# A change to a kernel

A Trainium2 kernel in raw Bass. Each change is traced through the code before it is run; then its result is given, and at the end why.

## The inputs

From the reference program:

~~~python
D_MODEL = 1024
BATCH = 1
SEQ = 512
DEPTH = 2
N_META = 16
C_CONV = D_MODEL
CONV_K = 31
HEAD_DIM = 64
N_HEADS = D_MODEL // (2 * HEAD_DIM)
V_DIM = 2 * HEAD_DIM
Q_W = N_HEADS * 2 * HEAD_DIM
K_W = N_HEADS * 2 * HEAD_DIM
V_W = N_HEADS * V_DIM
GATE_W = 2 * D_MODEL
N_IN = 2 * C_CONV + Q_W + K_W + V_W + GATE_W
SPLITS = (2 * C_CONV, 2 * C_CONV + Q_W, 2 * C_CONV + Q_W + K_W, 2 * C_CONV + Q_W + K_W + V_W)
D_FF = 4 * D_MODEL
ROPE_THETA = 10000.0
BLOCK_Q = 128
NORM_EPS = 1e-6
SUBLN_EPS = 1e-5
kernel_name = 'hybrid_conformer_conv_diff_attn_gated'
_drawn_inputs = setup_inputs
def setup_inputs(seed: int = 0) -> dict:
    key = jax.random.key(seed)
    ks = jax.random.split(key, 20)
    f32 = jnp.float32
    nrm = lambda k, shape, s: jax.random.normal(k, shape, f32) * s
    return {
        'x': nrm(ks[0], (BATCH, SEQ, D_MODEL), 1.0),
        'meta_tokens': nrm(ks[1], (N_META, D_MODEL), 1.0),
        'norm_mix': 1.0 + nrm(ks[2], (DEPTH, D_MODEL), 0.02),
        'w_in': nrm(ks[3], (DEPTH, D_MODEL, N_IN), D_MODEL ** -0.5),
        'b_glu': nrm(ks[4], (DEPTH, 2 * C_CONV), 0.02),
        'conv_w': nrm(ks[5], (DEPTH, CONV_K, C_CONV), CONV_K ** -0.5),
        'conv_b': nrm(ks[6], (DEPTH, C_CONV), 0.02),
        'conv_ln_g': 1.0 + nrm(ks[7], (DEPTH, C_CONV), 0.02),
        'conv_ln_b': nrm(ks[8], (DEPTH, C_CONV), 0.02),
        'w_pw': nrm(ks[9], (DEPTH, C_CONV, D_MODEL), C_CONV ** -0.5),
        'b_pw': nrm(ks[10], (DEPTH, D_MODEL), 0.02),
        'q_norm': 1.0 + nrm(ks[11], (DEPTH, HEAD_DIM), 0.02),
        'k_norm': 1.0 + nrm(ks[12], (DEPTH, HEAD_DIM), 0.02),
        'lambdas': nrm(ks[13], (DEPTH, 4, HEAD_DIM), 0.1),
        'subln': 1.0 + nrm(ks[14], (DEPTH, V_DIM), 0.02),
        'w_o': nrm(ks[15], (DEPTH, D_MODEL, D_MODEL), D_MODEL ** -0.5),
        'norm_mlp': 1.0 + nrm(ks[16], (DEPTH, D_MODEL), 0.02),
        'w_up': nrm(ks[17], (DEPTH, D_MODEL, D_FF), D_MODEL ** -0.5),
        'w_down': nrm(ks[18], (DEPTH, D_FF, D_MODEL), 0.5 * D_FF ** -0.5),
    }
def setup_inputs(seed=0):
    import zlib
    import numpy as np
    out = dict(_drawn_inputs(seed))
    spreads = {}
    factors = {'norm_mix': 2.897,
     'b_glu': 5.955,
     'conv_b': 3.32,
     'conv_ln_g': 5.775,
     'conv_ln_b': 6.531,
     'b_pw': 3.861,
     'q_norm': 5.998,
     'k_norm': 7.381,
     'subln': 5.524,
     'norm_mlp': 3.897}
    for name, (base, spread) in spreads.items():
        noise = np.random.default_rng([zlib.crc32(name.encode()), seed]).standard_normal(out[name].shape)
        drawn = base * np.exp(spread * noise) if base else spread * noise
        out[name] = __import__('jax').numpy.asarray(drawn.astype(out[name].dtype))
    for name, factor in factors.items():
        out[name] = (out[name] * factor).astype(out[name].dtype)
    return out
~~~

## The kernel

This version passes the check below. Parts that the changes do not touch are left out, as marked.

~~~python
import math
from contextlib import ExitStack
import numpy as np
import concourse.bass as bass
from concourse import mybir
ACT = mybir.ActivationFunctionType
ALU = mybir.AluOpType
AX_X = mybir.AxisListType.X
F32 = mybir.dt.float32
F32R = mybir.dt.float32r
BF16 = mybir.dt.bfloat16
I32 = mybir.dt.int32
ds = bass.ds
P = 128
LAYERS = 2
D = 1024
NT = D // P
SEQ = 512
META = 16
T = META + SEQ
TAPS = 31
PAD = TAPS - 1
HEADS = 8
HD = 64
NORM_EPS = 1e-6
SUBLN_EPS = 1e-5
SCALE = HD ** -0.5
MASKED = -1e30
ROPE_THETA = 10000.0
TOK = [(0, META)] + [(META + P * i, P) for i in range(SEQ // P)]
NTOK = len(TOK)
SLAB = NT * 2 * P
N_GLU, N_QKV, N_GATE, N_PW, N_O, N_MLP = 8, 12, 8, 4, 4, 32
S_QKV = N_GLU
S_GATE = S_QKV + N_QKV
S_PW = S_GATE + N_GATE
S_O = S_PW + N_PW
S_MLP = S_O + N_O
SLABS = S_MLP + N_MLP
MLP_ORDER = [("up", 0), ("up", 1), ("down", 0), ("up", 2), ("down", 1), ("up", 3), ("down", 2), ("down", 3)]
A_GLU, A_GATE, A_PW, A_O, A_MLP = 0, 16, 32, 40, 48
A_TILES = A_MLP + 64
V_NMIX, V_NMLP, V_BA, V_BG, V_CB, V_LNG, V_LNB, V_BPW, V_SUB, V_CW = 0, 8, 16, 24, 32, 40, 48, 56, 64, 65
V_N = V_CW + NT * TAPS
R_COS, R_SIN, R_QN, R_KN, R_LAM = 0, NTOK * HD, 2 * NTOK * HD, 2 * NTOK * HD + HD, 2 * NTOK * HD + 2 * HD
R_N = R_LAM + 4 * HD
WIDTH = [META + P * i for i in range(NTOK)]
E_OFF = [1344, 1200, 928, 528, 0]
E_N = 1360
S_AT = {4: (0, 0), 3: (1, 0), 2: (2, 0), 1: (2, 272), 0: (2, 432)}
S_TAIL = (2, 416)
FRONT = 512
GROUPS = [[2, 1, 0, "tail"], [4], [3]]
DVE_PAIRS = 3
EARLY = 11
POOL_TILES = (2 * DVE_PAIRS, 2 * DVE_PAIRS + 1)
BLOCK = {(4, 1): 0, (4, 2): 1, (4, 3): 2, (4, 4): 3, (3, 1): 4, (3, 2): 5, (3, 3): 6, (1, 1): 7,
         (2, 1): 8, (2, 2): 9, (0, 0): 10, (1, 0): 11, (2, 0): 12, (3, 0): 13, (4, 0): 14}
ROUNDS = [[(4, 1), (4, 2), (4, 3), (4, 4)], [(3, 1), (3, 2), (3, 3), (1, 1)], [(2, 1), (2, 2), (0, 0)],
          [(1, 0), (2, 0), (3, 0), (4, 0)]]
def vector_evicts(hh):
    return hh % 2 == 1 or hh == HEADS - 2
class Count:
    def __init__(self, eng, sem):
        self.eng, self.sem, self.n, self.off, self.layer = eng, sem, 0, None, 0
    def value(self, back=0):
        return self.n - back if self.off is None else self.off + (self.n - back)
    def mark(self, ins):
        ins.then_inc(self.sem, 1)
        self.n += 1
    def link(self, ins, back=0):
        self.mark(ins)
        if self.off is not None or self.n > back:
            self.eng.wait_ge(self.sem, self.value(back))
    def enter(self, i, per, first=0):
        self.start, self.per, self.off = self.n, per, (i - first) * per
    def leave(self, turns):
        assert self.n - self.start == self.per, (self.n - self.start, self.per)
        self.n, self.off = self.start + turns * self.per, None
def announce(eng, ins, sem, value):
    ins.then_inc(sem, 1)
    eng.wait_ge(sem, value)
def turns(eng, n, body, chain=None, per=0, peel=False):
    if peel:
        body(0)
    first = int(peel)
    with eng.Fori(first, n) as i:
        if chain:
            chain.enter(i, per, first)
        body(i)
    if chain:
        chain.leave(n - first)
def span(layer):
    return (0, T, 2) if layer < LAYERS - 1 else (META, SEQ, 1)
def q_tiles(layer):
    return range(NTOK) if layer < LAYERS - 1 else range(1, NTOK)
def b_tiles(layer):
    return [("v", t) for t in range(NTOK)] + [("q", t) for t in q_tiles(layer)] + [("k", t) for t in range(NTOK)]
def b_before(layer, pair):
    per = [len(b_tiles(l)) for l in range(LAYERS)]
    return 4 * sum(per[:layer]) + pair * per[layer]
def b_of(layer, what):
    return NTOK if what == "v" else NTOK + len(q_tiles(layer)) + (NTOK if what == "k" else 0)
EARLY_GATES = 8
def schedule(layer, stage):
    h0, h1, pair = 2 * stage - 2, 2 * stage - 1, stage - 1
    s = lambda h, c: [("s", h, c), ("e", h, c)]
    late_pv, late_y = ([("pv", h0 - 1)], [("y", h0 - 1)]) if stage > 1 else ([], [])
    if stage == 4:
        gates = iter([("gate", k, half) for k in range(EARLY_GATES) for half in range(2)])
        g = lambda n: [next(gates) for _ in range(n)]
        return (late_pv + g(2) + [("q", pair)] + g(2) + late_y + [("k", pair, 0)] + g(1) + [("k", pair, 1)] + s(h0, 0) + g(1) + s(h0, 1) + g(2)
                + [("s", h1, 0)] + g(1) + [("t", h0, 0)] + g(1) + [("t", h0, 1), ("e", h1, 0)] + g(1) + [("pv", h0)] + s(h1, 1) + g(2)
                + [("y", h0)] + g(1) + [("t", h1, 0)] + g(1) + [("t", h1, 1), ("pv", h1)] + g(1) + [("y", h1)])
    after = {}
    if stage:
        after = {0: late_pv, 2: [("q", pair)], 3: late_y, 4: [("k", pair, 0)], 5: [("k", pair, 1)] + s(h0, 0), 6: s(h0, 1), 8: [("s", h1, 0)],
                 9: [("t", h0, 0)], 10: [("t", h0, 1), ("e", h1, 0)], 11: [("pv", h0)] + s(h1, 1), 14: [("t", h1, 0), ("t", h1, 1), ("y", h0)]}
    steps, n = [], len(b_tiles(layer))
    for j in range(n):
        steps.append(("tile", j))
        for k in after:
            if (k if k < 9 else k + n - 3 * NTOK) == j:
                steps += after[k]
    return steps
def transpose_rounds():
    order = []
    for layer in range(LAYERS):
        meta = layer < LAYERS - 1
        for stage in range(5):
            for what, x, *part in schedule(layer, stage):
                if what == "q":
                    order += [("q", layer, x, h) for h in range(2)]
                elif what == "k":
                    order += [("k", layer, x, 1)] if part[0] else [("meta", layer, x), ("k", layer, x, 0)]
                elif what == "t":
                    order += [("p", layer, x, 2 * part[0] + r) for r in range(2)]
                elif what == "pv" and meta:
                    order += [("o0", layer, x)]
                elif what == "y":
                    order += [("y", layer, x)] + ([("y0", layer, x)] if meta else [])
    return {name: n for n, name in enumerate(order)}
ROUND = transpose_rounds()
def build(nc, x_t, w_slabs, pvecs, rows_in, ident_in, mask_in, identb_in, out, h_spill):
    ctx = ExitStack()
    with ctx:
        sem = lambda name: ctx.enter_context(nc.semaphore(name))
        base = -(-nc.sbuf_base // 64) * 64
        def region(size):
            nonlocal base
            at, base = base, base + -(-size // 32) * 32
            return at
        def at(name, shape, dt, offset):
            return nc.alloc_sbuf_tensor_at(name, shape, dt, offset=offset)
        ROW = T * 4
        r_a, r_u, r_x, r_o = region(NT * ROW), region(2 * NT * ROW), region(NT * (T + PAD) * 4), region(NT * ROW)
# ... lines 157 to 179 left out
        e = at("e", [P, 2, E_N], F32, c); c += 2 * E_N * 4
        a_t = at("a_t", [P, 15, P], F32, c); c += 15 * P * 4
        es_eps = at("es_eps", [P, 2, 8], F32, c); c += 2 * 8 * 4
        q_new = at("q_new", [P, 4 * NTOK], F32, c); c += -(-4 * NTOK * 4 // 32) * 32
# ... lines 184 to 196 left out
        def small(name, shape, dt=F32):
            n = int(np.prod(shape[1:])) * (2 if dt == BF16 else 4)
            return at(name, shape, dt, region(n))
# ... lines 200 to 224 left out
        psum = ctx.enter_context(nc.psum_tensor("psum", [P, 8, 512], F32))
        S_BANK, T_BANK, PV_BANK = 2, 5, 7
# ... lines 227 to 232 left out
        a_full, b_full, s_full, t_full, pv_full = (sem(x) for x in ("a_full", "b_full", "s_full", "t_full", "pv_full"))
        st_full = sem("st_full")
        a_free, b_free, t_free = ([sem(f"{x}{k}") for k in range(2)] for x in ("a_free", "b_free", "t_free"))
# ... lines 236 to 254 left out
        def mid4(ap, n):
            return ap.rearrange("p t (o d) -> p t o d", o=1).to_broadcast([P, ap.shape[1], n, ap.shape[2]])
        def a_ps(layer, slot, full=False):
            lo, n, k = (0, T, 2) if full else span(layer)
            return psum[:, 2 * slot:2 * slot + k, 0:n // k]
        def row(ap, layer, full=False):
            lo, n, k = (0, T, 2) if full else span(layer)
            return ap[:, lo:lo + n].rearrange("p (a b) -> p a b", a=k)
        def rown(ap, i, layer, full=False):
            lo, n, k = (0, T, 2) if full else span(layer)
            return ap[:, ds(i, 1), lo:lo + n].rearrange("p o (a b) -> p (o a) b", a=k)
        def a_wait(eng, layer, slab, tile, k, col):
            if col == 0:
                eng.wait_ge(a_full, k + ((layer * A_TILES + tile) // 2 + 1))
            else:
                eng.wait_ge(w_used, k + (layer * SLABS + slab + 1))
        def a_read(layer, tile, k):
            return k + ((layer * A_TILES + tile) // 2 + 1)
        def b_read_wait(eng, n):
            for k in range(2):
                eng.wait_ge(b_free[k], (n + 1 - k) // 2)
        def round_wait(eng, n):
            for m in (n - 1, n):
                eng.wait_ge(t_free[m % 2], m // 2 + 1)
        def st_ps(layer, full=False):
            lo, n, k = (0, T, 2) if full else span(layer)
            return psum[:, T_BANK:T_BANK + k, 0:n // k]
        def conv_tap(layer, first, k, j):
            lo, n, _ = span(layer)
            w = pvec[:, ds(first * TAPS + (V_CW + j * TAPS + k), 1)]
            x = xg[:, ds(first + j, 1), lo + k:lo + k + n]
            acc = conv[:, ds(first + j, 1), lo:lo + n]
            if k == 0:
                return nc.vector.tensor_scalar(acc, x, w, pvec[:, ds(first + (V_CB + j), 1)], ALU.mult, ALU.add)
            return nc.vector.scalar_tensor_tensor(out=acc, in0=x, scalar=w, in1=acc, op0=ALU.mult, op1=ALU.add)
        def late_taps(chain):
            for first in range(0, 2 * DVE_PAIRS, 2):
                for k in range(EARLY, TAPS):
                    for j in range(2):
                        chain.link(conv_tap(chain.layer, first, k, j), back=0 if k == TAPS - 1 and j else 1)
                        yield
# ... lines 296 to 316 left out
            def split(b, nth, first=False):
                pool.wait_ge(w_landed[b], 16 * nth + 16)
                if not first:
                    pool.wait_ge(w_used, 2 * nth + (b - 1))
                nc.gpsimd.tensor_tensor(tick[:], ones[:, 0:1], ones[:, 0:1], ALU.mult)
                chain.link(nc.gpsimd.tensor_scalar(w_hi[:, b, :], w_raw[:, b, :], 1.0, 1.0, ALU.mult, ALU.mult))
                nc.gpsimd.tensor_tensor(w_lo[:, b, :], w_raw[:, b, :], w_hi[:, b, :], ALU.subtract).then_inc(w_ready, 1)
            def splits(first, last):
                with pool.Fori(0, last - first) as i:
                    chain.enter(i, 2)
                    for b in range(2):
                        split(b, i + first)
                chain.leave(last - first)
# ... lines 330 to 351 left out
            def turn(layer, pair, x):
                b_read_wait(pool, b_before(layer, pair) + b_of(layer, "qk"[x]))
                nth = (layer * 4 + pair) * 2 + x
                if nth:
                    pool.wait_ge(roped, nth)
                x4 = raw[:, x].rearrange("p t (g d) -> p t g d", d=HD)
                t4 = rtmp[:].rearrange("p t (g d) -> p t g d", d=HD)
                H2 = HD // 2
                nc.gpsimd.tensor_tensor(t4[:, :, :, 0:H2], x4[:, :, :, H2:HD], mid4(tabs[:, x, 1, :, 0:H2], 4), ALU.mult)
                nc.gpsimd.tensor_tensor(t4[:, :, :, H2:HD], x4[:, :, :, 0:H2], mid4(tabs[:, x, 1, :, H2:HD], 4), ALU.mult).then_inc(turned, 1)
# ... lines 362 to 383 left out
        def _(pe):
# ... lines 385 to 399 left out
                def body(i, hook=None):
                    for b in range(2):
                        pe.wait_ge(w_ready, i * 2 + (s0 + b + 1))
                        for col in range(2):
                            if n0 or b or not isinstance(i, int):
                                pe.wait_ge(a_free[col], i * 2 + (n0 // 2 + b))
                            last = a_tile(layer, col, b, col, src, full, ready if not (b or col) else None)
                            last.then_inc(w_used if col else a_full, 1)
                            if hook:
                                hook()
                                hook = None
# ... lines 411 to 415 left out
            def partition_sums(layer, ready, value, src, full=False, cols=False):
                lo, n, k = (0, T, 2) if full else span(layer)
                n //= k
                pe.wait_ge(ready, value)
                for j in range(k):
                    last = nc.tensor.matmul(psum[:, T_BANK + j, 0:n], ones[:], src[:, lo + j * n:lo + j * n + n], start=True, stop=True)
                if cols:
                    for t, (t0, tn) in enumerate(TOK):
                        last = nc.tensor.matmul(psum[0:tn, PV_BANK, 2 * t:2 * t + 2], src[:, t0:t0 + tn], ones[:, 0:2], start=True, stop=True)
                last.then_inc(st_full, 1)
            def b_tile(layer, n, b, t):
                t0, tn = TOK[t]
                if n >= 2:
                    pe.wait_ge(b_free[n % 2], n // 2)
                for kc in range(NT):
                    for m, (part, w) in enumerate([(0, w_hi), (1, w_hi), (0, w_lo)]):
                        last = nc.tensor.matmul(psum[0:tn, n % 2, 0:2 * P], u[:, part, kc, t0:t0 + tn], w[:, b, kc * 2 * P:(kc + 1) * 2 * P],
                                                start=(kc == 0 and m == 0), stop=(kc == NT - 1 and m == 2))
                last.then_inc(w_used if t == NTOK - 1 else b_full, 1)
            def t_round(name):
                n = ROUND[name]
                if n >= 2:
                    pe.wait_ge(t_free[n % 2], n // 2)
                return T_BANK + n % 2
            def scores(layer, hh, c):
                done = (layer * HEADS + hh) * 2 + c
                round_wait(pe, ROUND["k", layer, hh // 2, hh % 2])
                rows64 = slice(HD * c, HD * c + HD)
                def unit(i, k0, k1, bank, at0, m0):
                    t0, tn = TOK[i]
                    o = psum[0:tn, S_BANK + bank, at0:at0 + k1 - k0]
                    for m, (qp, kp) in enumerate([(0, 0), (0, 1), (1, 0)]):
                        nc.tensor.matmul(o, qk[rows64, 0, hh % 2, qp, t0:t0 + tn], qk[rows64, 1, hh % 2, kp, k0:k1], start=(m == 0), stop=False)
                    dk = min(k1, WIDTH[i]) - max(k0, t0)
                    d0 = at0 + max(k0, t0) - k0
                    return nc.tensor.matmul(psum[0:tn, S_BANK + bank, d0:d0 + dk], identb[0:tn, 0:tn], maskb[0:tn, m0:m0 + dk], start=False, stop=True)
# ... lines 452 to 460 left out
            def transposes(layer, hh, half):
                pe.wait_ge(p_ready, layer * HEADS + hh + 1)
                for r, blocks in list(enumerate(ROUNDS))[2 * half:2 * half + 2]:
                    bank = t_round(("p", layer, hh, r))
                    for k, (i, j) in enumerate(blocks):
                        if i not in q_tiles(layer):
                            continue
                        qn, (k0, kn) = TOK[i][1], TOK[j]
                        last = nc.tensor.transpose(psum[0:kn, bank, k * P:k * P + qn], e[0:qn, 0, E_OFF[i] + k0:E_OFF[i] + k0 + kn], ident[0:qn, 0:qn])
                    last.then_inc(t_full, 1)
            def values(layer, hh):
                g = layer * HEADS + hh
                round_wait(pe, ROUND["p", layer, hh, 3])
                b_read_wait(pe, b_before(layer, hh // 2) + b_of(layer, "v"))
                if g:
                    pe.wait_ge(y_ready, g)
                cut = slice(hh % 2 * P, hh % 2 * P + P)
                for i in range(1, NTOK):
                    for j in range(i + 1):
                        kn = TOK[j][1]
                        last = nc.tensor.matmul(psum[:, PV_BANK, (i - 1) * P:i * P], a_t[0:kn, BLOCK[i, j], :], v_sb[0:kn, hh // 2 % 2, j, cut],
                                                start=(j == 0), stop=(j == i))
                last.then_inc(pv_full, 1)
                if 0 in q_tiles(layer):
                    bank = t_round(("o0", layer, hh))
                    nc.tensor.matmul(psum[0:META, bank, 0:P], a_t[0:META, BLOCK[0, 0], 0:META], v_sb[0:META, hh // 2 % 2, 0, cut],
                                     start=True, stop=True).then_inc(t_full, 1)
            def y_transposes(layer, hh):
                pe.wait_ge(y_ready, layer * HEADS + hh + 1)
                bank = t_round(("y", layer, hh))
                for i in range(1, NTOK):
                    last = nc.tensor.transpose(psum[:, bank, (i - 1) * P:i * P], y[:, i, :], ident[:])
                last.then_inc(t_full, 1)
                if 0 in q_tiles(layer):
                    bank = t_round(("y0", layer, hh))
                    nc.tensor.transpose(psum[:, bank, 0:META], y[0:META, 0, :], ident[0:META, 0:META]).then_inc(t_full, 1)
            def qk_transposes(layer, pair, name, head):
                x = "qk".index(name)
                pe.wait_ge(roped, (layer * 4 + pair) * 2 + x + 1)
                if head == 0:
                    bank = t_round(("meta", layer, pair))
                    for y_ in range(0 if 0 in q_tiles(layer) else 1, 2):
                        for hh in range(2):
                            last = nc.tensor.transpose(psum[:, bank, (2 * y_ + hh) * META:(2 * y_ + hh + 1) * META],
                                                       raw[0:META, y_, 0, hh * P:hh * P + P], ident[0:META, 0:META])
                    last.then_inc(t_full, 1)
                for hh in range(2) if head is None else [head]:
                    bank = t_round((name, layer, pair, hh))
                    for t in range(1, NTOK):
                        last = nc.tensor.transpose(psum[:, bank, (t - 1) * P:t * P], raw[:, x, t, hh * P:hh * P + P], ident[:])
                    last.then_inc(t_full, 1)
            def early_gate(layer, k, half):
                slab, n = layer * SLABS + S_GATE + k // 2, layer * A_TILES + A_GATE + k
                if half == 0:
                    if k % 2 == 0:
                        pe.wait_ge(w_ready, slab + 1)
                    if k:
                        pe.wait_ge(a_free[(k - 1) % 2], (n - 1) // 2 + 1)
                    else:
                        b_read_wait(pe, b_before(layer, 4))
                last = a_tile(layer, 0, slab % 2, k % 2, u, blocks=range(half * NT // 2, (half + 1) * NT // 2))
                if half:
                    last.then_inc(w_used if k % 2 else a_full, 1)
            pe.wait_ge(const_ready, 1)
            pe.wait_ge(in_landed, 48)
            for layer in range(LAYERS):
# ... lines 527 to 530 left out
                for stage in range(5):
                    tiles, n = b_tiles(layer), b_before(layer, stage)
                    for step, x, *c in schedule(layer, stage):
# ... lines 534 to 548 left out
                        elif step == "y":
                            y_transposes(layer, x)
                pe.wait_ge(exp_done, (layer + 1) * HEADS * 2 * 3)
                pe.wait_ge(a_free[1], (layer * A_TILES + A_GATE + EARLY_GATES) // 2)
                round_wait(pe, max(n for name, n in ROUND.items() if name[1] == layer))
                partition_sums(layer, ln_ready, layer + 1, ln_sum)
                a_slabs(layer, S_GATE + 4, A_GATE + 8, 1, u, None)
# ... lines 556 to 567 left out
        def _(act):
            chain = Count(act, a_chain)
            link = chain.link
            def norm_tile(i, k, par, layer, gain, dst, full=False):
                if not (isinstance(k, int) and k < 2):
                    act.wait_ge(u_ready, k - 1)
                lo, n, _ = (0, T, 2) if full else span(layer)
                nc.scalar.activation(sq[:, par, lo:lo + n],
                                     h[:, ds(i, 1), lo:lo + n].rearrange("p o n -> p (o n)"), ACT.Square)
                nc.scalar.mul(dst[:, 0, ds(i, 1), lo:lo + n].rearrange("p o n -> p (o n)"),
                              h[:, ds(i, 1), lo:lo + n].rearrange("p o n -> p (o n)"), pvec[:, ds(gain + i, 1)]).then_inc(u_hi, 1)
            def b_evict(layer, pair, j, what, t):
# ... lines 580 to 586 left out
                if what == "v":
                    if pair == 0 and t == 0:
                        act.wait_ge(raw_clear, layer + 1)
                    if t == 0 and (layer or pair > 1):
                        act.wait_ge(pv_full, layer * HEADS + max(0, 2 * pair - 2))
                        if pair > 1 and 0 in q_tiles(layer):
                            act.wait_ge(t_full, ROUND["o0", layer, 2 * pair - 3] + 1)
                    nc.scalar.mul(v_sb[0:tn, pair % 2, t, :], psum[0:tn, n % 2, 0:2 * P], rs_t[0:tn, t:t + 1]).then_inc(b_free[n % 2], 1)
                else:
                    x = "qk".index(what)
                    if pair:
                        act.wait_ge(t_full, ROUND["k", layer, pair - 1, 1] + 1)
                    nc.scalar.copy(raw[0:tn, x, t, :], psum[0:tn, n % 2, 0:2 * P])
                    act.wait_ge(b_free[(n - 1) % 2], (n - 1) // 2 + 1)
# ... lines 601 to 603 left out
            def exps(layer, hh, c):
                g = (layer * HEADS + hh) * 2 + c
                act.wait_ge(max_ready, 2 * g + 1)
                if c == 0 and hh:
                    act.wait_ge(t_full, ROUND["p", layer, hh - 1, 3] + 1)
                x = hh % 2 * 2 + c
                for group in GROUPS:
# ... lines 611 to 615 left out
                            ins = nc.scalar.activation(e[:, c, E_OFF[4] + FRONT:E_OFF[4] + T], psum[:, S_BANK + bank, at0:at0 + T - FRONT], ACT.Exp,
                                                       bias=nb[:, c, 4:5], scale=q_scale[:, 4, x:x + 1], accum_out=es[:, c, 5:6])
                        elif i in q_tiles(layer):
                            tn, w = TOK[i][1], min(WIDTH[i], FRONT)
                            bank, at0 = S_AT[i]
                            ins = nc.scalar.activation(e[0:tn, c, E_OFF[i]:E_OFF[i] + w], psum[0:tn, S_BANK + bank, at0:at0 + w], ACT.Exp,
                                                       bias=nb[0:tn, c, i:i + 1], scale=q_scale[0:tn, i, x:x + 1], accum_out=es[0:tn, c, i:i + 1])
                    ins.then_inc(exp_done, 1)
            def at_evict(layer, hh, half):
                g = layer * HEADS + hh
                if g:
                    act.wait_ge(pv_full, g)
                    if 0 in q_tiles(layer) and hh:
                        act.wait_ge(t_full, ROUND["o0", layer, hh - 1] + 1)
                for r in (2 * half, 2 * half + 1):
                    if r == 0 and vector_evicts(hh):
                        continue
                    n = ROUND["p", layer, hh, r]
                    act.wait_ge(t_full, n + 1)
                    k, kn = (2 if r == 2 else 4), (META if r == 3 else P)
                    b0 = BLOCK[ROUNDS[r][0]]
                    last = nc.scalar.copy(a_t[0:kn, b0:b0 + k, :], psum[0:kn, T_BANK + n % 2, 0:k * P].rearrange("p (a b) -> p a b", a=k))
                    if r == 2 and 0 in q_tiles(layer):
                        last = nc.scalar.copy(a_t[0:META, BLOCK[0, 0], 0:META], psum[0:META, T_BANK + n % 2, 2 * P:2 * P + META])
                    last.then_inc(t_free[n % 2], 1)
            def o_squares(layer, hh):
                g = layer * HEADS + hh
                act.wait_ge(pv_full, g + 1)
                if g:
                    prev = (layer, hh - 1) if hh else (layer - 1, HEADS - 1)
                    act.wait_ge(t_full, ROUND[("y0" if 0 in q_tiles(prev[0]) else "y",) + prev] + 1)
                if 0 in q_tiles(layer):
                    n = ROUND["o0", layer, hh]
                    act.wait_ge(t_full, n + 1)
                    link(nc.scalar.activation(y[0:META, 0, :], psum[0:META, T_BANK + n % 2, 0:P], ACT.Square, accum_out=osq[0:META, 0:1]))
                    nc.scalar.copy(y[0:META, 0, :], psum[0:META, T_BANK + n % 2, 0:P]).then_inc(t_free[n % 2], 1)
                for i in range(1, NTOK):
                    last = nc.scalar.activation(y[:, i, :], psum[:, PV_BANK, (i - 1) * P:i * P], ACT.Square, accum_out=osq[:, i:i + 1])
                last.then_inc(o_sq, 1)
            def y_evict(layer, hh):
                if hh == HEADS - 2:
                    act.wait_ge(conv_pool, (layer + 1) * 2)
                n = ROUND["y", layer, hh]
                act.wait_ge(t_full, n + 1)
                nc.scalar.mul(o_t[:, hh, META:T], psum[:, T_BANK + n % 2, :], sub_g[:, 0:1]).then_inc(t_free[n % 2], 1)
                if 0 in q_tiles(layer):
                    n = ROUND["y0", layer, hh]
                    act.wait_ge(t_full, n + 1)
                    nc.scalar.mul(o_t[:, hh, 0:META], psum[:, T_BANK + n % 2, 0:META], sub_g[:, 0:1]).then_inc(t_free[n % 2], 1)
            def qk_evict(layer, pair, name, head):
                x = "qk".index(name)
                if head == 0:
                    n = ROUND["meta", layer, pair]
                    act.wait_ge(t_full, n + 1)
                    x0 = 0 if 0 in q_tiles(layer) else 1
                    nc.scalar.copy(qk[:, x0:2, :, 0, 0:META], psum[:, T_BANK + n % 2, 2 * x0 * META:4 * META].rearrange("p (x h m) -> p x h m", x=2 - x0, h=2)).then_inc(qk_hi, 1)
                for hh in range(2) if head is None else [head]:
                    n = ROUND[name, layer, pair, hh]
                    act.wait_ge(t_full, n + 1)
                    nc.scalar.copy(qk[:, x, hh, 0, META:T], psum[:, T_BANK + n % 2, :]).then_inc(qk_hi, 1)
            act.wait_ge(const_ready, 1)
            for layer in range(LAYERS):
# ... lines 678 to 692 left out
                nc.scalar.activation(lam[:, 0:2], lam[:, 0:2], ACT.Exp).then_inc(lam_exp, 1)
                for stage in range(5):
                    for step, x, *c in schedule(layer, stage):
                        if step == "tile":
                            b_evict(layer, stage, x, *b_tiles(layer)[x])
                        elif step in ("q", "k"):
                            qk_evict(layer, x, step, c[0] if c else None)
# ... lines 700 to 707 left out
                def gate_sigmoid(first, last):
                    for k in range(first, last):
                        act.wait_ge(a_free[k % 2], a_read(layer, A_GATE, k // 2))
                        nc.scalar.activation(sg[:, k, lo:lo + n], sg[:, k, lo:lo + n], ACT.Sigmoid).then_inc(gate_out, 1)
# ... lines 712 to 740 left out
                        def body(i):
                            for j in range(2):
                                a_wait(act, layer, S_MLP + 4 * kk, A_MLP + 8 * kk, i, j)
                                if r0 or not isinstance(i, int):
                                    act.wait_ge(hid_ready, i * 2 + (r0 + j - 1))
                                nc.scalar.activation(row(relu[:, j, :], layer), a_ps(layer, j), ACT.Relu).then_inc(a_free[j], 1)
                                act.wait_ge(a_free[j], a_read(layer, A_MLP + 8 * kk, i))
                                nc.scalar.activation(hid[g % 2][:, 0, ds(i * 2 + j, 1), lo:lo + n].rearrange("p o n -> p (o n)"),
                                                     relu[:, j, lo:lo + n], ACT.Square).then_inc(hid_hi, 1)
# ... lines 750 to 762 left out
        def _(dve):
            chain = Count(dve, v_chain)
            link = chain.link
            V = nc.vector
            def norm_tile(i, k, par, layer, gain, dst, full=False):
                lo, n, _ = (0, T, 2) if full else span(layer)
                dve.wait_ge(u_hi, k + 1)
                link(V.tensor_tensor(sumsq[:, lo:lo + n], sumsq[:, lo:lo + n], sq[:, par, lo:lo + n], ALU.add))
                announce(dve, V.scalar_tensor_tensor(out=dst[:, 1, ds(i, 1), lo:lo + n], in0=h[:, ds(i, 1), lo:lo + n],
                                              scalar=pvec[:, ds(gain + i, 1)], in1=dst[:, 0, ds(i, 1), lo:lo + n],
                                              op0=ALU.mult, op1=ALU.subtract), u_ready, k + 1)
            def newton(y_, v_, t_):
                link(V.tensor_tensor(t_, y_, y_, ALU.mult))
                link(V.scalar_tensor_tensor(out=t_, in0=t_, scalar=-0.5, in1=v_, op0=ALU.mult, op1=ALU.mult))
                link(V.scalar_tensor_tensor(out=y_, in0=t_, scalar=1.5, in1=y_, op0=ALU.add, op1=ALU.mult))
            def rsqrt(n):
                v_, y_, t_ = nw_v[:, 0:n], nw_y[:, 0:n], nw_a[:, 0:n]
                link(V.tensor_scalar(t_.bitcast(I32), v_.bitcast(I32), 1, None, ALU.logical_shift_right))
                link(V.tensor_scalar(y_.bitcast(I32), t_.bitcast(I32), -1.0, float(0x5f3759df), ALU.mult, ALU.add))
                for _ in range(3):
                    newton(y_, v_, t_)
            def rope_stats(layer, pair, x):
                b_read_wait(dve, b_before(layer, pair) + b_of(layer, "qk"[x]))
                for t in range(NTOK):
                    i = V.tensor_scalar(nw_v[:, 4 * t:4 * t + 4], ssq[:, x, 4 * t:4 * t + 4], 1.0 / HD, eps_t[:, t:t + 1], ALU.mult, ALU.add)
                    chain.mark(i)
                dve.wait_ge(v_chain, chain.value())
                rsqrt(4 * NTOK)
                if x == 0:
                    link(V.tensor_scalar(q_new[:], nw_y[:], SCALE, None, ALU.mult))
            def rope(layer, pair, x):
                nth = (layer * 4 + pair) * 2 + x
                if x == 0:
                    chain.mark(V.tensor_copy(q_scale[:].rearrange("p t g -> p (t g)"), q_new[:]))
                dve.wait_ge(turned, nth + 1)
                x4 = raw[:, x].rearrange("p t (g d) -> p t g d", d=HD)
                link(V.tensor_tensor(x4, x4, mid4(tabs[:, x, 0], 4), ALU.mult))
                if x == 0:
                    announce(dve, V.tensor_tensor(raw[:, x], raw[:, x], rtmp[:], ALU.add), roped, nth + 1)
                else:
                    link(V.tensor_tensor(raw[:, x], raw[:, x], rtmp[:], ALU.add))
                    r3 = raw[:, x].rearrange("p t (g d) -> p (t g) d", d=HD)
                    announce(dve, V.tensor_tensor(r3, r3, bcast(nw_y[:], HD), ALU.mult), roped, nth + 1)
            def bcast(ap, n):
                return ap.rearrange("p (g o) -> p g o", o=1).to_broadcast([P, ap.shape[1], n])
            def mid(ap, n):
                return ap.rearrange("p (o d) -> p o d", o=1).to_broadcast([P, n, ap.shape[1]])
            def add_square(layer, i):
                lo, n, _ = span(layer)
                dve.wait_ge(squared, layer * NT + i + 1)
                if i == 0:
                    ins = V.tensor_copy(ln_sum[:, lo:lo + n], m_tmp[:, 0, lo:lo + n])
                else:
                    ins = V.tensor_tensor(ln_sum[:, lo:lo + n], ln_sum[:, lo:lo + n], m_tmp[:, i % 2, lo:lo + n], ALU.add)
                announce(dve, ins, sq_used, layer * NT + i + 1)
            def silu_lo(layer, i):
                lo, n, _ = span(layer)
                dve.wait_ge(silu_hi, layer * NT + i + 1)
                V.tensor_tensor(cact[:, 1, i, lo:lo + n], conv[:, i, lo:lo + n], cact[:, 0, i, lo:lo + n], ALU.subtract).then_inc(cact_ready, 1)
            def maxima(layer, hh, c):
                g = (layer * HEADS + hh) * 2 + c
                if g >= 2:
                    dve.wait_ge(exp_done, 3 * (g - 1))
                x = hh % 2 * 2 + c
                for n, group in enumerate(GROUPS):
                    dve.wait_ge(s_full, 3 * g + n + 1)
                    for i in group:
                        if i == "tail":
                            bank, at0 = S_TAIL
                            chain.mark(V.reduce_max(mx[:, c, 5:6], psum[:, S_BANK + bank, at0:at0 + T - FRONT], AX_X))
                        elif i in q_tiles(layer):
                            tn = TOK[i][1]
                            bank, at0 = S_AT[i]
                            chain.mark(V.reduce_max(mx[0:tn, c, i:i + 1], psum[0:tn, S_BANK + bank, at0:at0 + min(WIDTH[i], FRONT)], AX_X))
                    if n == 1:
                        dve.wait_ge(v_chain, chain.value())
                        link(V.tensor_tensor(mx[:, c, 4:5], mx[:, c, 4:5], mx[:, c, 5:6], ALU.max))
                    if n >= 1:
                        dve.wait_ge(v_chain, chain.value())
                        j = slice(0, NTOK) if n == 1 else slice(3, 4)
                        announce(dve, V.scalar_tensor_tensor(out=nb[:, c, j], in0=mx[:, c, j], scalar=-1.0,
                                                             in1=q_scale[:, j, x:x + 1].rearrange("p t o -> p (t o)"), op0=ALU.mult, op1=ALU.mult), max_ready, 2 * g + n)
            def combine(layer, hh):
                g = layer * HEADS + hh
                dve.wait_ge(exp_done, 3 * 2 * (g + 1))
                link(V.tensor_tensor(es[:, :, 4:5], es[:, :, 4:5], es[:, :, 5:6], ALU.add))
                chain.mark(V.scalar_tensor_tensor(out=es_eps[:, hh % 2, 0:NTOK], in0=es[:, 0, 0:NTOK], scalar=SUBLN_EPS, in1=es[:, 0, 0:NTOK], op0=ALU.mult, op1=ALU.mult))
                link(V.reciprocal(er[:, 0, 0:NTOK], es[:, 1, 0:NTOK]))
                link(V.scalar_tensor_tensor(out=er[:, 1, 0:NTOK], in0=er[:, 0, 0:NTOK], scalar=lam[:, 3:4], in1=es[:, 0, 0:NTOK], op0=ALU.mult, op1=ALU.mult))
                for i in q_tiles(layer):
                    tn = TOK[i][1]
                    cut = slice(E_OFF[i], E_OFF[i] + WIDTH[i])
                    ins = V.scalar_tensor_tensor(out=e[0:tn, 0, cut], in0=e[0:tn, 1, cut], scalar=er[0:tn, 1, i:i + 1], in1=e[0:tn, 0, cut],
                                                 op0=ALU.mult, op1=ALU.add)
                    if i == 4:
                        announce(dve, ins, p_ready, g + 1)
                    else:
                        chain.mark(ins)
                dve.wait_ge(v_chain, chain.value())
            def at_evict(layer, hh):
                g, n = layer * HEADS + hh, ROUND["p", layer, hh, 0]
                if g:
                    dve.wait_ge(pv_full, g)
                dve.wait_ge(t_full, n + 1)
                V.tensor_copy(a_t[:, 0:4, :], psum[:, T_BANK + n % 2, :].rearrange("p (a b) -> p a b", a=4)).then_inc(t_free[n % 2], 1)
            def subln(layer, hh):
                g = layer * HEADS + hh
                dve.wait_ge(o_sq, g + 1)
                link(V.scalar_tensor_tensor(out=nw_v[:, 0:NTOK], in0=osq[:, 0:NTOK], scalar=1.0 / P, in1=es_eps[:, hh % 2, 0:NTOK], op0=ALU.mult, op1=ALU.add))
                rsqrt(NTOK)
                for i in q_tiles(layer):
                    tn = TOK[i][1]
                    if i:
                        src = psum[:, PV_BANK, (i - 1) * P:i * P]
                    else:
                        n = ROUND["o0", layer, hh]
                        dve.wait_ge(t_free[n % 2], n // 2 + 1)
                        src = y[0:META, 0, :]
                    ins = V.tensor_scalar(y[0:tn, i, :], src, nw_y[0:tn, i:i + 1], None, ALU.mult)
                    if i == 0:
                        chain.mark(ins)
                    elif i == NTOK - 1:
                        announce(dve, ins, y_ready, g + 1)
                    else:
                        chain.mark(ins)
                dve.wait_ge(v_chain, chain.value())
            def qk_evict(layer, pair, name, head=None):
                x = "qk".index(name)
                hi = (layer * 4 + pair) * 5 + 2 * x
                hi += name == "k"
                if head == 0:
                    n = ROUND["meta", layer, pair]
                    dve.wait_ge(qk_hi, hi)
                    for y_ in range(0 if 0 in q_tiles(layer) else 1, 2):
                        ins = V.tensor_tensor(qk[:, y_, :, 1, 0:META], psum[:, T_BANK + n % 2, 2 * y_ * META:(2 * y_ + 2) * META].rearrange("p (h m) -> p h m", h=2),
                                              qk[:, y_, :, 0, 0:META], ALU.subtract)
                    ins.then_inc(t_free[n % 2], 1)
                for hh in range(2) if head is None else [head]:
                    n = ROUND[name, layer, pair, hh]
                    dve.wait_ge(qk_hi, hi + hh + 1)
                    V.tensor_tensor(qk[:, x, hh, 1, META:T], psum[:, T_BANK + n % 2, :], qk[:, x, hh, 0, META:T], ALU.subtract).then_inc(t_free[n % 2], 1)
            def gate(layer, k):
                a_wait(dve, layer, S_GATE, A_GATE, k // 2, k % 2)
                slot = 0 if k < EARLY_GATES else k % 2
                V.tensor_tensor(row(sg[:, k, :], layer), a_ps(layer, slot), row(r_inv[:], layer), ALU.mult).then_inc(a_free[k % 2], 1)
# ... lines 908 to 910 left out
            for layer in range(LAYERS):
# ... lines 912 to 926 left out
                def glu_body(i):
                    early = []
                    if not isinstance(i, int):
                        early = [(k, j) for k in range(EARLY) for j in range(2)]
                    def some_early(m):
                        for _ in range(m):
                            if early:
                                link(conv_tap(layer, i * 2 - 2, *early.pop(0)), back=1 if early else 0)
# ... lines 935 to 973 left out
                taps = late_taps(chain)
                def some_taps(m):
                    for _ in range(m):
                        next(taps, None)
                def ln_sums():
                    dve.wait_ge(conv_pool, (layer + 1) * 2)
                    link(V.tensor_tensor(ln_sum[:, lo:lo + n], conv[:, 0, lo:lo + n], conv[:, 1, lo:lo + n], ALU.add))
                    for i in range(2, NT):
                        ins = V.tensor_tensor(ln_sum[:, lo:lo + n], ln_sum[:, lo:lo + n], conv[:, i, lo:lo + n], ALU.add)
                        if i == NT - 1:
                            announce(dve, ins, ln_ready, layer + 1)
                        else:
                            link(ins)
                for stage in range(5):
                    h0, h1 = 2 * stage - 2, 2 * stage - 1
                    last = stage == 4
                    if stage == 0:
                        some_taps(28)
                        rope_stats(layer, 0, 0)
                        rope(layer, 0, 0)
                        some_taps(12)
                        continue
                    rope_stats(layer, stage - 1, 1)
                    rope(layer, stage - 1, 1)
                    if last:
                        gate(layer, 0)
                    if stage > 1:
                        subln(layer, h0 - 1)
                    qk_evict(layer, stage - 1, "q")
                    if last:
                        gate(layer, 1)
                    else:
                        some_taps(3)
                    qk_evict(layer, stage - 1, "k", 0)
                    qk_evict(layer, stage - 1, "k", 1)
                    if not last:
                        some_taps(3)
                    maxima(layer, h0, 0)
                    if last:
                        gate(layer, 2)
                    else:
                        some_taps(1)
                    maxima(layer, h0, 1)
                    if last:
                        some_taps(1)
                    combine(layer, h0)
                    if last:
                        gate(layer, 3)
                        maxima(layer, h1, 0)
                        some_taps(3)
                        at_evict(layer, h0)
                        gate(layer, 4)
                        some_taps(6)
                        subln(layer, h0)
                        gate(layer, 5)
                        maxima(layer, h1, 1)
                        some_taps(2)
                        combine(layer, h1)
                        gate(layer, 6)
                        at_evict(layer, h1)
                        for _ in taps:
                            pass
                        ln_sums()
                        subln(layer, h1)
                        gate(layer, 7)
                    else:
                        some_taps(3)
                        maxima(layer, h1, 0)
                        some_taps(8)
                        rope_stats(layer, stage, 0)
                        maxima(layer, h1, 1)
                        combine(layer, h1)
                        at_evict(layer, h1)
                        subln(layer, h0)
                        rope(layer, stage, 0)
                dve.wait_ge(st_full, layer * 4 + 2)
                link(V.tensor_scalar(row(ln_mean[:], layer), st_ps(layer), 1.0 / D, None, ALU.mult))
                for i in range(NT):
                    announce(dve, V.tensor_tensor(conv[:, i, lo:lo + n], conv[:, i, lo:lo + n], ln_mean[:, lo:lo + n], ALU.subtract), centred, layer * NT + i + 1)
                    if i:
                        add_square(layer, i - 1)
                    if i in (3, 7):
                        gate(layer, EARLY_GATES + i // 4)
                add_square(layer, NT - 1)
                for k in (2, 3):
                    gate(layer, EARLY_GATES + k)
                dve.wait_ge(st_full, layer * 4 + 3)
                announce(dve, V.tensor_scalar(row(ln_mean[:], layer), st_ps(layer), 1.0 / D, NORM_EPS, ALU.mult, ALU.add), var_ready, layer + 1)
# ... lines 1062 to 1075 left out
                def pw_body(i):
                    for j in range(2):
                        ch = i * 2 + j
                        a_wait(dve, layer, S_PW, A_PW, i, j)
                        announce(dve, V.scalar_tensor_tensor(out=row(m_tmp[:, j, :], layer), in0=a_ps(layer, j), scalar=pvec[:, ds(ch + V_BPW, 1)],
                                                      in1=row(sg[:, ds(ch * 2, 1), :].rearrange("p o n -> p (o n)"), layer), op0=ALU.add, op1=ALU.mult), a_free[j], a_read(layer, A_PW, i))
                        link(V.tensor_tensor(g_tmp[:, j:j + 1, lo:lo + n], sg[:, ds(ch * 2 + 1, 1), lo:lo + n], o_t[:, ds(ch, 1), lo:lo + n], ALU.mult))
                        announce(dve, V.tensor_tensor(m_tmp[:, j, lo:lo + n], m_tmp[:, j, lo:lo + n], g_tmp[:, j, lo:lo + n], ALU.add), m_in, ch + (layer * NT + 1))
                        dve.wait_ge(m_hi, ch + (layer * NT + 1))
                        announce(dve, V.tensor_tensor(u[:, 1, ds(ch, 1), lo:lo + n], m_tmp[:, j:j + 1, lo:lo + n], u[:, 0, ds(ch, 1), lo:lo + n], ALU.subtract), m_ready, ch + (layer * NT + 1))
# ... lines 1086 to 1088 left out
                def o_body(i):
                    for j in range(2):
                        ch = i * 2 + j
                        a_wait(dve, layer, S_O, A_O, i, j)
                        announce(dve, V.tensor_tensor(rown(h, ch, layer), a_ps(layer, j), rown(h, ch, layer), ALU.add), a_free[j], a_read(layer, A_O, i))
                        norm_tile(ch, ch + (layer * 2 + 1) * NT, j, layer, V_NMLP, u2)
# ... lines 1095 to 1098 left out
                        def up_body(i):
                            for j in range(2):
                                ch = i * 2 + j
                                dve.wait_ge(hid_hi, ch + (r0 + 1))
                                link(V.tensor_tensor(relu2[:, lo:lo + n], relu[:, j, lo:lo + n], relu[:, j, lo:lo + n], ALU.mult))
                                announce(dve, V.tensor_tensor(hid[g % 2][:, 1, ds(ch, 1), lo:lo + n].rearrange("p o n -> p (o n)"), relu2[:, lo:lo + n],
                                                       hid[g % 2][:, 0, ds(ch, 1), lo:lo + n].rearrange("p o n -> p (o n)"), ALU.subtract), hid_ready, ch + (r0 + 1))
# ... lines 1106 to 1115 left out
                        def down_body(i):
                            for j in range(2):
                                ch = i * 2 + j
                                a_wait(dve, layer, S_MLP + 4 * kk, A_MLP + 8 * kk, i, j)
                                announce(dve, V.tensor_tensor(row(down_tmp[:], layer), a_ps(layer, j), row(r_inv2[:], layer), ALU.mult), a_free[j], a_read(layer, A_MLP + 8 * kk, i))
                                ins = V.tensor_tensor(rown(h, ch, layer), rown(h, ch, layer), row(down_tmp[:], layer), ALU.add)
                                if g == 3:
                                    announce(dve, ins, h_new, ch + (layer * NT + 1))
                                else:
                                    link(ins)
                                if norm:
                                    norm_tile(ch, ch + (layer * 2 + 2) * NT, j, layer, V_NMIX, u, full=True)
                        turns(dve, NT // 2, down_body, chain, 0 if g == 3 and not norm else 2)
def kernel(**inputs):
# ... lines 1130 to 1134 left out
    def slabs(w):
        return w.reshape(NT, P, -1, 2 * P).transpose(2, 1, 0, 3).reshape(-1, P, SLAB)
    def pairs(w):
        return w.reshape(D, 2, NT, P).transpose(0, 2, 1, 3).reshape(D, -1)
# ... lines 1139 to 1150 left out
    def col(v):
        return v.reshape(-1, P).T
# ... lines 1153 to 1164 left out
    rep = lambda v: np.tile(v.reshape(1, -1), (P, 1))
# ... lines 1166 to 1170 left out
    for name, a in [("x_t", x_t), ("w_slabs", w_slabs), ("pvecs", pvecs), ("rows", rows), ("ident", ident), ("mask", mask), ("identb", ident.astype(ml_dtypes.bfloat16))]:
        arrays[name] = np.ascontiguousarray(a)
        args.append(nc.dram_tensor(name, arrays[name].shape, mybir.dt.from_np(arrays[name].dtype), kind="ExternalInput").ap())
    out = nc.dram_tensor("out", (P, NT, SEQ), F32, kind="ExternalOutput").ap()
    spill = nc.dram_tensor("h_spill", (P, NT, T), F32, kind="Internal").ap()
# ... lines 1176 to 1179 left out
~~~

## The check

Each version is built for the chip and then run in the instruction-level simulator with its race detector on. The run must end, and the outputs must be finite and agree with the reference within bounds. A version can fail by a data race, a semaphore race, a deadlock, NaN or inf, wrong values, a read of memory that it has not written, or a refusal by the build. The simulator fills memory that was never written with NaN and refuses most reads of bytes that still belong to an earlier tile.

## Change 1, to the kernel above

~~~diff
--- before.py
+++ after.py
@@ -106,16 +106,17 @@
     h0, h1, pair = 2 * stage - 2, 2 * stage - 1, stage - 1
     s = lambda h, c: [("s", h, c), ("e", h, c)]
     late_pv, late_y = ([("pv", h0 - 1)], [("y", h0 - 1)]) if stage > 1 else ([], [])
+    early_y = [("y", h0 - 2)] if stage > 1 else []
     if stage == 4:
         gates = iter([("gate", k, half) for k in range(EARLY_GATES) for half in range(2)])
         g = lambda n: [next(gates) for _ in range(n)]
-        return (late_pv + g(2) + [("q", pair)] + g(2) + late_y + [("k", pair, 0)] + g(1) + [("k", pair, 1)] + s(h0, 0) + g(1) + s(h0, 1) + g(2)
+        return (early_y + late_pv + g(2) + [("q", pair)] + g(2) + late_y + [("k", pair, 0)] + g(1) + [("k", pair, 1)] + s(h0, 0) + g(1) + s(h0, 1) + g(2)
                 + [("s", h1, 0)] + g(1) + [("t", h0, 0)] + g(1) + [("t", h0, 1), ("e", h1, 0)] + g(1) + [("pv", h0)] + s(h1, 1) + g(2)
                 + [("y", h0)] + g(1) + [("t", h1, 0)] + g(1) + [("t", h1, 1), ("pv", h1)] + g(1) + [("y", h1)])
     after = {}
     if stage:
-        after = {0: late_pv, 2: [("q", pair)], 3: late_y, 4: [("k", pair, 0)], 5: [("k", pair, 1)] + s(h0, 0), 6: s(h0, 1), 8: [("s", h1, 0)],
-                 9: [("t", h0, 0)], 10: [("t", h0, 1), ("e", h1, 0)], 11: [("pv", h0)] + s(h1, 1), 14: [("t", h1, 0), ("t", h1, 1), ("y", h0)]}
+        after = {0: early_y + late_pv, 2: [("q", pair)], 3: late_y, 4: [("k", pair, 0)], 5: [("k", pair, 1)] + s(h0, 0), 6: s(h0, 1), 8: [("s", h1, 0)],
+                 9: [("t", h0, 0)], 10: [("t", h0, 1), ("e", h1, 0)], 11: [("pv", h0)] + s(h1, 1), 14: [("t", h1, 0), ("t", h1, 1)]}
     steps, n = [], len(b_tiles(layer))
     for j in range(n):
         steps.append(("tile", j))
@@ -988,10 +989,10 @@
                     h0, h1 = 2 * stage - 2, 2 * stage - 1
                     last = stage == 4
                     if stage == 0:
-                        some_taps(28)
+                        some_taps(30)
                         rope_stats(layer, 0, 0)
                         rope(layer, 0, 0)
-                        some_taps(12)
+                        some_taps(14)
                         continue
                     rope_stats(layer, stage - 1, 1)
                     rope(layer, stage - 1, 1)
@@ -1005,12 +1006,12 @@
                     else:
                         some_taps(3)
                     qk_evict(layer, stage - 1, "k", 0)
+                    some_taps(3 if last else 5)
                     qk_evict(layer, stage - 1, "k", 1)
-                    if not last:
-                        some_taps(3)
                     maxima(layer, h0, 0)
                     if last:
                         gate(layer, 2)
+                        some_taps(1)
                     else:
                         some_taps(1)
                     maxima(layer, h0, 1)
~~~

### Trace

1. The diff, hunk by hunk.
 - `early_y = [("y", h0 - 2)] if stage > 1 else []`: a new step list naming the previous stage's even head. It touches `y`, the T banks, `t_full`, `t_free` and `o_t`.
 - Stage 4's list now begins `early_y + late_pv`.
 - Stages 1 to 3: `0: early_y + late_pv`, and `("y", h0)` is dropped from entry 14.
 - Vector, stage 0: taps 28 to 30 and 12 to 14. They touch `conv` and `v_chain`.
 - Vector, stages 1 to 4: `some_taps(3 if last else 5)` goes between the two k evictions, the three taps after them go away, and one tap is added after `gate(layer, 2)` when last.

2. Is every head still transposed once? Stage 2 emits y 0 and y 1, stage 3 emits y 2 and y 3, and stage 4 (h0 = 6) emits y 4, y 5, y 6 and y 7. All eight heads appear once, so `ROUND` has every key.

3. Do the round numbers move? `transpose_rounds` skips "tile" steps. Only tiles lie between the old place of y h0 (after the last tile of stage s) and the new place (after tile 0 of stage s+1), where it still precedes `late_pv`. The order is therefore unchanged. For layer 0, from stage 1 on:
 - q: 0, 1
 - meta: 2
 - k head 0: 3, and k head 1: 4
 - p of head 0: 5 to 8
 - o0 of head 0: 9
 - p of head 1: 10 to 13
 - y of head 0: 14, and y0 of head 0: 15

 o0 of head 1 then follows as round 16. Bank parity is kept.

4. What did move is the position of tile 0 of the next stage relative to y h0. At layer 0, stage 2, the schedule opens: `("tile", 0)`, `("y", 0)`, `("pv", 1)`, `("tile", 1)`. The tensor and scalar queues both iterate over `schedule(layer, stage)`, each in that order. Does tile 0 need anything that now lies behind y 0?

5. Scalar side, tile 0 of stage 2: `b_evict(layer, stage, x, *b_tiles(layer)[x])` with pair = 2, what = "v", t = 0. The printed lines are:
 - `if t == 0 and (layer or pair > 1): act.wait_ge(pv_full, layer * HEADS + max(0, 2 * pair - 2))`, that is `pv_full >= 2`;
 - `if pair > 1 and 0 in q_tiles(layer): act.wait_ge(t_full, ROUND["o0", layer, 2 * pair - 3] + 1)`. Layer 0 has 0 in `q_tiles`, so this is `ROUND["o0", 0, 1] + 1` = 17.

 These protect the `v_sb` slot 0 still used by head 1. The scalar queue cannot pass this tile until round 16 is complete on the tensor engine.

6. Tensor side, after tile 0's matmuls (they write PSUM bank n % 2 and need older `b_free` values and their weights).
 - `y_transposes(0, 0)` waits `y_ready >= 1`, from `subln(layer, h0)` on the vector engine at the end of its stage 1. That needs `o_sq >= 1`, which `o_squares` of head 0 raises and whose inputs all lie in stage 1.
 - Round 14 waits `t_free[0] >= 7`, meaning even rounds 0 to 12 are freed. Round 15 waits `t_free[1] >= 7`, meaning odd rounds 1 to 13.
 - Rounds 10 to 13 are freed by the two `at_evict` functions in stage 1; head 1 has `vector_evicts` true, so the vector engine frees round 10.

 Both y rounds proceed, and `t_full` reaches 16.

7. Next is `values(0, 1)`. `round_wait(pe, ROUND["p", layer, hh, 3])` is for round 13: rounds 12 and 13 are freed. `y_ready >= 1` holds. The main PV matmuls run and `pv_full` becomes 2, so the first scalar wait of step 5 is met. Then:
 - `bank = t_round(("o0", layer, hh))` with n = 16 gives `pe.wait_ge(t_free[n % 2], n // 2)`, that is `t_free[0] >= 8`.

 The even rounds before 16 are 0, 2, 4, 6, 8, 10, 12 and 14, exactly eight. Round 14 must have been freed.

8. Who frees round 14? `y_evict(layer, hh)` on the scalar engine does: `nc.scalar.mul(o_t[:, hh, META:T], psum[:, T_BANK + n % 2, :], sub_g[:, 0:1]).then_inc(t_free[n % 2], 1)`. The dispatch lines of the scalar loop for "y" are left out, but the loop takes steps in schedule order and "tile" 0 is a printed branch that comes first. The other printed `t_free` increments belong to other rounds: p, o0 and y0 on the scalar engine, and p round 0, q, k and meta on the vector engine. No later even round can make up the count, because the tensor engine is stopped at round 16.

9. The chain closes. Scalar tile 0 waits `t_full >= 17`; the seventeenth increment is o0 of head 1. That matmul waits `t_free[0] >= 8`; the eighth increment is `y_evict(0, 0)`. That eviction stands behind scalar tile 0. Neither side can move. In the kernel before the change, y 0 sat after the last tile of stage 1, so its eviction preceded tile 0 of stage 2 on the scalar queue, and round 14 was freed before the wait for 17.

10. Could reordering save it? `wait_ge` blocks its own queue. The Trainium skill states that the scalar queue is strict FIFO and that TensorE only pulls weight loads ahead while its matmuls keep program order. No other instruction can supply the missing count.

11. Remaining places: taps. `late_taps` yields 3 pairs × 20 taps × 2 = 120. New consumption is 30 + 14 = 44 in stage 0. Stages 1 to 3 take 3 + 5 + 1 + 3 + 8 = 20 each, 60 in all. Stage 4 takes 3 + 1 + 1 + 3 + 6 + 2 = 16. The total is 120, and the `for _ in taps` drain still ends the generator. The last tap links with back 0, so `ln_sums` sees finished data from these taps.

12. Is a tap between the two k evictions safe? It reads `xg`, `pvec` and `conv` and writes `conv`, while the evictions read PSUM and write `qk`. With back 1 one tap may be in flight, but consecutive taps alternate between two channels, so the accumulate being read is two taps old and waited for. The tap changes close clean.

13. Stage 4 has no tile before y 4, so `early_y` is harmless there. Layer 1 has no o0 round, so that arm of the wait is absent. Stage 3 of layer 0 repeats the cycle of step 9, but stage 2 is met first.

14. Weighing: the taps and numbering are sound, while the wait cycle between the scalar and tensor queues at layer 0, stage 2 follows from printed lines with exact counts and holds on every schedule. The forecast is a hang: the scalar engine at `t_full >= 17`, the tensor engine at `t_free[0] >= 8`.

Verdict before the run: it deadlocks (chance of passing: 3 in 100).

### Result

The version deadlocked.

~~~text
DeadlockException: Deadlock detected!
simulate(): machine quiescent with 36 timeline(s) still parked — deadlock:
  core 0 I-11783: parked on SemWait { wait: SyncWait { sync_type: semaphore, id: 116, ant_name: Some("t_full"), wait_mode: sem_ge_imm, wait_value: Some(17), wait_reg: None }, receive_overhead_ns: 8 }
  core 0 I-14707: parked on SemWait { wait: SyncWait { sync_type: semaphore, id: 150, ant_name: Some("o_sq"), wait_mode: sem_ge_imm, wait_value: Some(2), wait_reg: None }, receive_overhead_ns: 7 }
[cut]
~~~

## Trying a fix

Step 9 of the trace found this cycle. `t_full` at 17 is the scalar queue in tile 0 of stage 2, ahead of `y_evict(0, 0)`; the cut message's `o_sq` at 2 matches vector `subln(0, 1)`. A repair must evict y 0 before that tile.

~~~diff
--- before.py
+++ after.py
@@ -694,5 +694,8 @@
                 nc.scalar.activation(lam[:, 0:2], lam[:, 0:2], ACT.Exp).then_inc(lam_exp, 1)
                 for stage in range(5):
-                    for step, x, *c in schedule(layer, stage):
+                    order = schedule(layer, stage)
+                    if order[1][0] == "y":
+                        order[:2] = order[1::-1]
+                    for step, x, *c in order:
                         if step == "tile":
                             b_evict(layer, stage, x, *b_tiles(layer)[x])
~~~

Only the scalar queue swaps its first two steps, in stages 2 and 3, so it regains its former order. The tensor queue keeps tile 0 before y; that tile needs only earlier evictions and its weights. Round 14 is then freed before o0 of head 1, and `t_full` can reach 17. Round numbers and increments stay. The remaining risks are a left-out weight wait tied to the old order and the moved taps; both look small. Chance of passing: 92 in 100.

The patched version passed the check.

The run confirms that the scalar swap ends the cycle and that tile 0's place on the tensor queue and the moved taps pass the check; the patched version was not run on a chip. "A repair must evict y 0 before that tile" is too strong: another engine could free round 14. The patch cures the fault, but gives up the scalar half of the delay, in layer 1 too, where no such cycle exists.

## Why change 1 failed

The rule comes from the code: a queue's wait must not need an increment that its own later step must first make possible. Before the change, y of the even head stood ahead of the next stage's tile 0 on the scalar queue, and that placement let the `b_evict` wait be met. A chip would hang too: the counts are the program's own, and the Trainium skill's page on debugging hangs names an unsatisfiable set of semaphore waits as a cause.

The trace in hindsight. The forecast of a deadlock was right, and step 9 decided it on the counts of steps 5 and 7. The tap total recounts to 44 + 60 + 16 = 120, and the patched version keeps the new tap placement and passes. Layer 1 recounts as free of the cycle: at stage 2 its tile waits for `pv_full` >= 10, which pv of head 1 raises without an o0 round. Step 8 rested on the left-out scalar dispatch of "y"; the two results bear its reading out. Step 13's repeat at stage 3 of layer 0 was not reached in the failing run; the patched version swaps the scalar steps there as well.

To carry over. When a step moves past another in a schedule that several in-order queues share, list what each queue waits for in the step passed over, and check that no such wait needs, directly or through the waits of other queues, an increment that the moved step now makes later on the same queue. Unchanged round numbers do not show this.
